# A change to a kernel

A Trainium2 kernel in raw Bass for eight cores. Each change is traced through the code before it is run; then its result is given, and at the end why.

## The reference

~~~python
import jax, jax.numpy as jnp
from jax import lax
import numpy as np
D_MODEL = 1024
BATCH = 2
SEQ = 8192
DEPTH = 1
HEAD_DIM = 128
ATT_HEADS = 4
DILATED_PAIRS = ((128, 1), (512, 4), (2048, 16))
N_DIL_GROUPS = len(DILATED_PAIRS)
Q_W = N_DIL_GROUPS * ATT_HEADS * HEAD_DIM
KV_W = ATT_HEADS * HEAD_DIM
POOL_WINDOWS = (2, 4, 8, 16)
N_POOL_GROUPS = len(POOL_WINDOWS)
POOL_GROUP_DIM = 128
POOL_W = N_POOL_GROUPS * POOL_GROUP_DIM
MIX_W = KV_W + POOL_W
IN_W = Q_W + 2 * KV_W + POOL_W
BLOCK = 128
ROT_DIM = HEAD_DIM // 4
ROT_HALF = ROT_DIM // 2
ROPE_THETA = 500000.0
N_MEM = 256
X_HEADS = 4
X_W = X_HEADS * HEAD_DIM
D_FF = ((8 * D_MODEL // 3 + 255) // 256) * 256
EPS = 1e-6
NEG_INF = -1e30
kernel_name = "hybrid_pool_dilated_attn_block"
def rms_norm(x, g):
    xf = x.astype(jnp.float32)
    y = xf * lax.rsqrt(jnp.mean(xf * xf, axis=-1, keepdims=True) + EPS)
    return (y * g.astype(jnp.float32)).astype(x.dtype)
def rope_partial(t, cos, sin):
    ex = tuple(range(2, t.ndim - 1))
    c = jnp.expand_dims(cos, ex)
    s = jnp.expand_dims(sin, ex)
    tr = t[..., :ROT_DIM].astype(jnp.float32)
    x1, x2 = tr[..., :ROT_HALF], tr[..., ROT_HALF:]
    rot = jnp.concatenate([x1 * c - x2 * s, x2 * c + x1 * s], axis=-1).astype(t.dtype)
    return jnp.concatenate([rot, t[..., ROT_DIM:]], axis=-1)
def dilated_branch(q, k, v, window, dilation):
    B, S, H, D = q.shape
    n_back = window // dilation
    L = S // dilation
    nb = -(-L // BLOCK)
    Lp = nb * BLOCK
    def to_sub(t):
        t = t.astype(jnp.float32).reshape(B, L, dilation, H, D).transpose(0, 2, 3, 1, 4)
        return jnp.pad(t, ((0, 0), (0, 0), (0, 0), (0, Lp - L), (0, 0)))
    def windows(t):
        tp = jnp.pad(t, ((0, 0), (0, 0), (0, 0), (BLOCK, 0), (0, 0)))
        tp = tp.reshape(B, dilation, H, nb + 1, BLOCK, D)
        return jnp.concatenate([tp[:, :, :, :-1], tp[:, :, :, 1:]], axis=4)
    qb = to_sub(q).reshape(B, dilation, H, nb, BLOCK, D)
    kw = windows(to_sub(k))
    vw = windows(to_sub(v))
    s = jnp.einsum('bdhnqc,bdhnkc->bdhnqk', qb, kw)
    qi = jnp.arange(BLOCK)[:, None]
    kj = jnp.arange(2 * BLOCK)[None, :]
    delta = qi + BLOCK - kj
    key_idx = jnp.arange(nb)[:, None, None] * BLOCK - BLOCK + kj[None]
    valid = (delta >= 0) & (delta <= n_back) & (key_idx >= 0)
    s = jnp.where(valid, s, NEG_INF)
    m = jnp.max(s, axis=-1)
    p = jnp.exp(s - m[..., None])
    l = jnp.sum(p, axis=-1)
    acc = jnp.einsum('bdhnqk,bdhnkc->bdhnqc', p, vw)
    acc = acc.reshape(B, dilation, H, Lp, D)[:, :, :, :L].transpose(0, 3, 1, 2, 4).reshape(B, S, H, D)
    m = m.reshape(B, dilation, H, Lp)[..., :L].transpose(0, 3, 1, 2).reshape(B, S, H)
    l = l.reshape(B, dilation, H, Lp)[..., :L].transpose(0, 3, 1, 2).reshape(B, S, H)
    return acc, m, l
def pool_mixer(u, pool_w, pool_scale):
    B, S, _ = u.shape
    uf = u.astype(jnp.float32).reshape(B, S, N_POOL_GROUPS, POOL_GROUP_DIM)
    c = jnp.cumsum(uf, axis=1)
    t = jnp.arange(S)
    outs = []
    for g, w in enumerate(POOL_WINDOWS):
        cg = c[:, :, g]
        shifted = jnp.pad(cg, ((0, 0), (w, 0), (0, 0)))[:, :S]
        count = jnp.minimum(t + 1, w).astype(jnp.float32)[None, :, None]
        outs.append((cg - shifted) / count - uf[:, :, g])
    d = jnp.stack(outs, axis=2).astype(u.dtype)
    y = jnp.einsum('bsgc,gce->bsge', d, pool_w).reshape(B, S, POOL_W)
    return y * pool_scale
def parallel_mixer(xn, cos, sin, w_in, q_norm_g, k_norm_g, pool_w, pool_scale, w_out):
    B, S, _ = xn.shape
    proj = xn @ w_in
    q, k, v, u = jnp.split(proj, [Q_W, Q_W + KV_W, Q_W + 2 * KV_W], axis=-1)
    q = q.reshape(B, S, N_DIL_GROUPS, ATT_HEADS, HEAD_DIM)
    k = k.reshape(B, S, ATT_HEADS, HEAD_DIM)
    v = v.reshape(B, S, ATT_HEADS, HEAD_DIM)
    q = rope_partial(rms_norm(q, q_norm_g), cos, sin) * (HEAD_DIM ** -0.5)
    k = rope_partial(rms_norm(k, k_norm_g), cos, sin)
    accs, ms, ls = [], [], []
    for g, (window, dilation) in enumerate(DILATED_PAIRS):
        a, m, l = dilated_branch(q[:, :, g], k, v, window, dilation)
        accs.append(a); ms.append(m); ls.append(l)
    ms = jnp.stack(ms)
    wts = jnp.exp(ms - jnp.max(ms, axis=0, keepdims=True))
    num = jnp.sum(wts[..., None] * jnp.stack(accs), axis=0)
    den = jnp.sum(wts * jnp.stack(ls), axis=0)
    attn = (num / den[..., None]).astype(xn.dtype).reshape(B, S, KV_W)
    pooled = pool_mixer(u, pool_w, pool_scale)
    return jnp.concatenate([attn, pooled], axis=-1) @ w_out
def memory_cross_attention(hn, mem_n, w_cq, w_ckv, cq_norm_g, ck_norm_g, w_co):
    B, S, _ = hn.shape
    M = mem_n.shape[1]
    q = (hn @ w_cq).reshape(B, S, X_HEADS, HEAD_DIM)
    k, v = jnp.split(mem_n @ w_ckv, 2, axis=-1)
    k = k.reshape(B, M, X_HEADS, HEAD_DIM)
    v = v.reshape(B, M, X_HEADS, HEAD_DIM)
    q = rms_norm(q, cq_norm_g).astype(jnp.float32) * (HEAD_DIM ** -0.5)
    k = rms_norm(k, ck_norm_g).astype(jnp.float32)
    p = jax.nn.softmax(jnp.einsum('bshd,bmhd->bhsm', q, k), axis=-1)
    o = jnp.einsum('bhsm,bmhd->bshd', p, v.astype(jnp.float32)).astype(hn.dtype)
    return o.reshape(B, S, X_W) @ w_co
def swiglu_ffn(hn, w_gate_up, w_down):
    g, u = jnp.split(hn @ w_gate_up, 2, axis=-1)
    return (jax.nn.silu(g) * u) @ w_down
def setup_inputs(seed: int = 0) -> dict:
    key = jax.random.key(seed)
    ks = jax.random.split(key, 24)
    f32 = jnp.float32
    def w(k, shape, fan_in):
        return jax.random.normal(k, shape, f32) * (fan_in ** -0.5)
    def gain(k, shape):
        return 1.0 + 0.02 * jax.random.normal(k, shape, f32)
    x = jax.random.normal(ks[0], (BATCH, SEQ, D_MODEL), f32)
    mem = jax.random.normal(ks[1], (BATCH, N_MEM, D_MODEL), f32)
    offset = jax.random.randint(ks[2], (BATCH, 1), 0, 4096, dtype=jnp.int32)
    positions = jnp.arange(SEQ, dtype=jnp.int32)[None, :] + offset
    return {
        "x": x,
        "mem": mem,
        "positions": positions,
        "mix_norm_g": gain(ks[3], (DEPTH, D_MODEL)),
        "w_in": w(ks[4], (DEPTH, D_MODEL, IN_W), D_MODEL),
        "q_norm_g": gain(ks[5], (DEPTH, HEAD_DIM)),
        "k_norm_g": gain(ks[6], (DEPTH, HEAD_DIM)),
        "pool_w": w(ks[7], (DEPTH, N_POOL_GROUPS, POOL_GROUP_DIM, POOL_GROUP_DIM), POOL_GROUP_DIM),
        "pool_scale": gain(ks[8], (DEPTH, POOL_W)),
        "w_out": w(ks[9], (DEPTH, MIX_W, D_MODEL), MIX_W),
        "cross_norm_g": gain(ks[10], (DEPTH, D_MODEL)),
        "mem_norm_g": gain(ks[11], (DEPTH, D_MODEL)),
        "w_cq": w(ks[12], (DEPTH, D_MODEL, X_W), D_MODEL),
        "w_ckv": w(ks[13], (DEPTH, D_MODEL, 2 * X_W), D_MODEL),
        "cq_norm_g": gain(ks[14], (DEPTH, HEAD_DIM)),
        "ck_norm_g": gain(ks[15], (DEPTH, HEAD_DIM)),
        "w_co": w(ks[16], (DEPTH, X_W, D_MODEL), X_W),
        "ffn_norm_g": gain(ks[17], (DEPTH, D_MODEL)),
        "w_gate_up": w(ks[18], (DEPTH, D_MODEL, 2 * D_FF), D_MODEL),
        "w_down": w(ks[19], (DEPTH, D_FF, D_MODEL), D_FF),
    }
def reference(x, mem, positions, mix_norm_g, w_in, q_norm_g, k_norm_g, pool_w, pool_scale, w_out,
              cross_norm_g, mem_norm_g, w_cq, w_ckv, cq_norm_g, ck_norm_g, w_co,
              ffn_norm_g, w_gate_up, w_down):
    inv_freq = ROPE_THETA ** (-jnp.arange(0, ROT_DIM, 2, dtype=jnp.float32) / ROT_DIM)
    ang = positions.astype(jnp.float32)[..., None] * inv_freq
    cos, sin = jnp.cos(ang), jnp.sin(ang)
    h = x
    for layer in range(DEPTH):
        h = h + parallel_mixer(rms_norm(h, mix_norm_g[layer]), cos, sin, w_in[layer],
                               q_norm_g[layer], k_norm_g[layer], pool_w[layer],
                               pool_scale[layer], w_out[layer])
        h = h + memory_cross_attention(rms_norm(h, cross_norm_g[layer]),
                                       rms_norm(mem, mem_norm_g[layer]), w_cq[layer],
                                       w_ckv[layer], cq_norm_g[layer], ck_norm_g[layer],
                                       w_co[layer])
        h = h + swiglu_ffn(rms_norm(h, ffn_norm_g[layer]), w_gate_up[layer], w_down[layer])
    return h
~~~

## The kernel

This version passes the check below. Parts that the changes do not touch are left out, as marked.

~~~python
import contextlib
import numpy as np
import concourse.bass as bass
import concourse.mybir as mybir
from concourse.bass_utils import run_bass_kernel_spmd
F32 = mybir.dt.float32
BF16 = mybir.dt.bfloat16
I32 = mybir.dt.int32
AF = mybir.ActivationFunctionType
ALU = mybir.AluOpType
EPOCH = 12000
NDMASEM = {"sp": 20, "pool": 6, "act": 8, "pe": 1, "dve": 1}
# ... lines 13 to 39 left out
class Prog:
    ENGS = ("pe", "act", "dve", "pool", "sp")
# ... lines 42 to 54 left out
        after = [k[1] for k in writes if isinstance(k, tuple) and k[0] == "~"]
# ... lines 56 to 92 left out
    def order(self):
# ... lines 94 to 143 left out
    def finalize_and_emit(self, final_wait_ops):
        nc = self.nc
        self.order()
# ... lines 147 to 151 left out
        with contextlib.ExitStack() as es:
# ... lines 153 to 176 left out
            def run_stream(e, eh):
# ... lines 178 to 201 left out
                if e == "sp":
# ... lines 203 to 207 left out
            with nc.Block() as block:
# ... lines 209 to 221 left out
                def _(eh):
                    run_stream("sp", eh)
            self.stats = stats
ARENA_BYTES = 207 * 1024
KB = 1024
C_CROSS, C_MEM, C_FFN, C_CQ, C_CK, C_MIX = 0, 8, 16, 24, 25, 26
C_CQS, C_EPS, C_HPI = 34, 35, 36
C_POS, C_INVF, C_ID, NCOL = 40, 72, 88, 216
SC = float(128.0 ** -0.5)
EPSV = 1e-6
def build_program():
    nc = bass.Bass("TRN2", target_bir_lowering=False)
    dt = lambda name, shape, dtp, kind="ExternalInput": nc.dram_tensor(name, shape, dtp, kind=kind).ap()
    xt_d = dt("xt", [32, 128, 1024], F32)
    xs_d = dt("xs", [32, 128, 1024], F32)
    xr_d = dt("xr", [4, 128, 4096], F32)
    mem_d = dt("memt", [128, 2048], F32)
    cols_d = dt("cols", [128, NCOL], F32)
# ... lines 240 to 252 stand in the diff
    v_dram = dt("v_scr", [4, 2 * TOK, 128], BF16, "Internal")
    es = contextlib.ExitStack()
    with es:
        arena = es.enter_context(nc.sbuf_tensor("arena", [128, ARENA_BYTES // 4], F32))
        psall = es.enter_context(nc.psum_tensor("psall", [128, 8 * 512], F32))
        psb = [psall[:, i * 512:(i + 1) * 512] for i in range(8)]
        P = Prog(nc)
        def view(off, nelem, dtp):
            off = int(round(off * KB)) if isinstance(off, float) else off
            sz = 2 if dtp == BF16 else 4
            assert off % 32 == 0, off
            nb = nelem * sz
            assert nb % 4 == 0 and off + nb <= ARENA_BYTES, (off, nb)
            v = arena[:, off // 4:(off + nb) // 4]
            if dtp != F32:
                v = v.bitcast(dtp)
            return v
        def ap2(v, p0, npart, col0, dims):
            pstride = v.ap[0][0]
            return bass.AP(v.tensor, v.offset + p0 * pstride + col0, [[pstride, npart]] + [list(d) for d in dims])
        def size(a):
            n = 1
            for d in list(a.ap)[1:]:
                n *= d[1]
            return n
        def nbytes(a):
            n = 4 if a.dtype != BF16 else 2
            for d in list(a.ap):
                n *= d[1]
            return n
        def MM(out, lhsT, rhs, start, stop, r, w):
            P.op("pe", lambda e: e.matmul(out, lhsT=lhsT, rhs=rhs, start=start, stop=stop), r, w, max(0.056, 0.003 + size(out) / 2400))
        def TR(out, in_, r, w):
            P.op("pe", lambda e: e.transpose(out=out, in_=in_, identity=ident), r, w, 0.057)
        def ACT(out, in_, func, r, w, bias=None, scale=None, acc=None):
            kw = {} if acc is None else {"accum_out": acc}
            if bias is not None:
                kw["bias"] = bias
            if scale is not None:
                kw["scale"] = scale
            P.op("act", lambda e: e.activation(out=out, in_=in_, func=func, **kw), r, w, 0.18 + 0.00085 * size(out))
# ... lines 294 to 298 left out
        def TS(eng, out, in0, s1, s2, op0, op1, r, w):
            c = dcost(eng, size(out), 0.0007)
            if op1 is None:
                P.op(eng, lambda e: e.tensor_scalar(out=out, in0=in0, scalar1=s1, scalar2=None, op0=op0), r, w, c)
            else:
                P.op(eng, lambda e: e.tensor_scalar(out=out, in0=in0, scalar1=s1, scalar2=s2, op0=op0, op1=op1), r, w, c)
# ... lines 305 to 311 left out
        def CP(eng, out, in_, r, w):
            if eng == "act":
                ACT(out, in_, AF.Copy, r, w)
            else:
                P.op(eng, lambda e: e.tensor_copy(out=out, in_=in_), r, w, dcost(eng, size(out), 0.0009))
        def MEMSET(eng, out, val, w):
            P.op(eng, lambda e: e.memset(out, val), (), w, 0.2)
        def DMA(q, out, in_, r, w, **kw):
            return P.dma(q, lambda e: e.dma_start(out=out, in_=in_, **kw), r, w, nbytes(in_))
        def WLOAD(out, in_, w, r=()):
            return P.dma("pool", lambda e: e.dma_start(out=out, in_=in_, max_dma_last_dim=4096), r, w, nbytes(in_))
        cols = view(0, C_POS, F32)
# ... lines 324 to 332 left out
        poolw = view(10 * KB, 512, BF16)
        stat = view(11 * KB, 256, F32)
        pooled = view(12 * KB, 4 * 2048, BF16)
        SLAB = [28 * KB + h * 20 * KB for h in range(4)]
        KT = [view(SLAB[h], 4096, BF16) for h in range(4)]
        QT = [[view(SLAB[h] + 8 * KB + g * 4 * KB, 2048, BF16) for g in range(3)] for h in range(4)]
        wch = [view(108 * KB + c * 8 * KB, 4096, BF16) for c in range(6)]
        xb = [view(156 * KB + i * 8 * KB, 4096, BF16) for i in range(3)]
        Z = 181 * KB + 256
        qs = [view(Z + i * 2 * KB, 1024, BF16) for i in range(3)]
        rt1 = [view(Z + 6 * KB + i * 2 * KB, 256, F32) for i in range(2)]
# ... lines 344 to 350 stand in the diff
        mk4 = view(203 * KB, 1024, BF16)
        mk1_0 = view(205 * KB, 1024, BF16)
        wst = [view(SLAB[i] + 8 * KB, 2048, F32) for i in range(4)]
        def over(keys):
            return [("~", k) for k in keys]
        def col(i, p0=0, n=128):
            return cols[p0:p0 + n, i:i + 1]
        CONSTS = ["cols"]
        def xs(T, kc):
            b = T // 4
            return xb[(b + 2) % 3][:, (T % 4) * 1024 + kc * 128:(T % 4) * 1024 + kc * 128 + 128]
# ... lines 362 to 368 stand in the diff
            i = (2 * load_w.order.index(c) + hf) % 4
            for k in range(4):
                kc = hf * 4 + k
                out = wch[c][:, kc * 512:(kc + 1) * 512]
                in_ = wst[i][:, k * 512:(k + 1) * 512]
                e = engs[k % len(engs)]
                if e == "act":
# ... lines 376 to 381 stand in the diff
            DMA("pool", o, xt_d[T0:T0 + n].rearrange("t p c -> p t c"), list(r),
                [("x", T0 + t) for t in range(n)] + [("~", ("x", T0 + t - 12)) for t in range(n)])
        posi = cload[:, C_POS:C_POS + 32].bitcast(I32)
        posf = view(21 * KB, 32, F32)
        invf = cload[:, C_INVF:C_INVF + 16]
        psc = view(22 * KB, 512, F32)
        pwf = view(24 * KB, 512, F32)
        DMA("sp", cload, cols_d, (), ["cload"])
        load_w(0, 0)
        load_x(0, 1)
        load_w(0, 1)
        load_x(1, 1)
        DMA("act", view(1 * KB, 256, F32), gain_d, (), ["gains0"])
        load_x(2, 1)
        load_x(3, 1)
        load_w(1, 0, r=[("ws", 0)])
        load_w(1, 1, r=[("ws", 1)])
# ... lines 399 to 401 left out
        CP("dve", cols, cload[:, 0:C_POS], ["cload"], ["cols", "eps"])
        CP("dve", ident, cload[:, C_ID:C_ID + 128], ["cload"], ["ident"])
# ... lines 404 to 406 left out
        CP("dve", posf, posi, ["cload"], ["posf"])
        TT("dve", ap2(ang, 0, 128, 0, [[16, 32], [1, 16]]), ap2(posf, 0, 128, 0, [[1, 32], [0, 16]]),
           ap2(invf, 0, 128, 0, [[0, 32], [1, 16]]), ALU.mult, ["posf", "cload"], ["ang"])
# ... lines 410 to 412 left out
        TS("dve", kf, ang, float(1.0 / (2 * np.pi)), RND, ALU.mult, ALU.add, ["ang"], ["kf"])
        TS("dve", kf, kf, RND, None, ALU.subtract, None, ["kf"], ["kf"])
        STT(ang, kf, -C1, ang, ALU.mult, ALU.add, ["kf", "ang"], ["ang"])
        STT(ang, kf, -C2, ang, ALU.mult, ALU.add, ["kf", "ang"], ["ang"])
        TS("dve", ang, ang, PI, -PI, ALU.min, ALU.max, ["ang"], ["ang"])
        STT(ang2, ang, -1.0, ang, ALU.mult, ALU.max, ["ang"], ["ang2"])
# ... lines 419 to 421 left out
        ACT(ap2(SS, 0, 128, 0, ss3), a3, AF.Sin, ["ang"], ["SS0"], scale=-1.0)
        ACT(cosT, ang2, AF.Sin, ["ang2", "cols"], ["cosT"], scale=-1.0, bias=col(C_HPI))
        scale_w(0, 0, ["dve", "act"])
        scale_w(0, 1, ["dve", "act"])
        TS("dve", cols[:, C_CQS:C_CQS + 1], cols[:, C_CQ:C_CQ + 1], SC, None, ALU.mult, None, ["cols"], ["cqs"])
        TS("dve", gk, gk, float(128.0 ** 0.5), None, ALU.mult, None, ["gains0"], ["gains"])
# ... lines 428 to 430 left out
        bankc = {"n": 0}
        pend = {}
        def at(slot, f):
            pend.setdefault(slot, []).append(f)
        def run_slot(slot):
            for f in pend.pop(slot, ()):
                f()
        NB = 5
        def unit(T, c):
            bk = bankc["n"] % NB
            bankc["n"] += 1
            for kc in range(8):
                MM(psb[bk], xs(T, kc), wch[c][:, kc * 512:(kc + 1) * 512], kc == 0, kc == 7,
                   [("x", T), ("w", c, kc)], [("ps", bk)])
            return bk
        ROW0 = 18
        rowb = [view(SLAB[i + 1] + 16 * KB, 1024, F32) for i in range(3)] + [view(202 * KB + 512, 1024, F32)]
        def row_i(T):
            return T % 3 if T < 20 else 3
        def load_row(T):
            DMA("sp", rowb[row_i(T)], xs_d[T], (), [("xrow", row_i(T))])
        def gunit(T):
            i = T % 8
            if T < ROW0:
                for kc in range(8):
                    MM(psb[7][:, 0:128], xs(T, kc), xs(T, kc), kc == 0, kc == 7, [("x", T)], [("ps", 7)])
                STT(junkD, psb[7][:, 0:128], 1.0 / D, ident, ALU.mult, ALU.mult, [("ps", 7), "ident"], [("s0", i)], acc=st(S0, i))
            else:
                j = row_i(T)
                ACT(rowb[j], rowb[j], AF.Square, [("xrow", j)], [("xrow", j), ("s0", i)], scale=float(D) ** -0.5, acc=st(S0, i))
            TS("dve", st(EP, i), st(S0, i), 128 * EPSV, 128 * EPSV * EPSV, ALU.mult, ALU.add, [("s0", i)], [("ep", i)])
            ACT(st(RR, i), st(S0, i), AF.Ln, [("s0", i), "eps"], [("rr", i)], bias=col(C_EPS))
            ACT(st(RR, i), st(RR, i), AF.Exp, [("rr", i)], [("rr", i)], scale=-0.5)
        qcnt = {"n": 0, "t": 0, "tr": 0, "c": 0}
        def qk_norm(slot, bk, j):
# ... lines 466 to 468 left out
            def f():
                ACT(sqb1[bi], psb[bk], AF.Square, [("ps", bk)], [("sqb", bi)])
                RED(st(SQ, si * 8 + j * 4, 4), sqb1[bi].rearrange("p (h d) -> p h d", h=4), [("sqb", bi)], [("ssq", si, j)])
            at(slot + 1, f)
        def qk_pair(slot, T, items):
# ... lines 474 to 480 left out
            def lnexp():
# ... lines 482 to 484 left out
                ACT(a, a, AF.Exp, [("rq", si)], [("rq", si)], scale=-0.5)
            def stts(j):
                bk, kind, g = items[j]
                gn = gq if kind == "q" else gk
                for h in range(4):
                    STT(q_[:, j * 512 + h * 128:j * 512 + (h + 1) * 128], psb[bk][:, h * 128:(h + 1) * 128],
                        st(RQ, si * 8 + j * 4 + h), gn, ALU.mult, ALU.mult, [("ps", bk), ("rq", si), "gains"], [("qs", qi, j, h)])
            qkeys = [("qs", qi, j, h) for j in range(len(items)) for h in range(4)]
            okeys = [("qs", qi, j, h) for j in range(2) for h in range(4)]
            def rope():
# ... lines 495 to 502 left out
                TT("pool", ap2(rt1[i], 0, 128, 0, t3), src, cc, ALU.mult, qkeys + ["cosT"], [("rt1", i)])
                TT("pool", ap2(rt2[i], 0, 128, 0, t3), swp, sn, ALU.mult, qkeys + ["SS0", "SS1"], [("rt2", i)])
                TT("pool", src, ap2(rt1[i], 0, 128, 0, t3), ap2(rt2[i], 0, 128, 0, t3), ALU.add,
                   [("rt1", i), ("rt2", i)], qkeys)
            def trs():
# ... lines 508 to 512 left out
                for j, (_, kind, g) in enumerate(items):
                    if j == 1 and T < 31:
                        at(slot + 6, lambda j=j: evac(j, b))
                    else:
                        evac(j, b)
            def evac(j, b):
                    pb = psb[b].bitcast(BF16)
                    kind, g = items[j][1:]
                    if kind == "k":
                        o = ap2(KT[0], 0, 128, T * 128, [[10 * KB, 4], [1, 128]])
                        i_ = ap2(pb, 0, 128, j * 512, [[128, 4], [1, 128]])
                        CP("dve", o, i_, [("ps", b)], [("KT", h, T) for h in range(4)])
                    else:
# ... lines 526 to 528 left out
                        CP("act" if j == 0 else "dve", o, i_, [("ps", b)],
                           [("QT", h, g, jt) for h in range(4)] + ([("~", k) for k in [("ws", i) for i in range(4)] + [("vst", i) for i in range(4, 8)] + [("xrow", i) for i in range(3)]] if jt < 4 else []))
            at(slot + 1, lnexp)
            for j in range(len(items)):
                at(slot + 2, lambda j=j: stts(j))
            at(slot + 2, rope)
            at(slot + 5, trs)
        def v_post(slot, T, bk):
            i = T % 8 if T < 16 else T % 4
            def f():
                ACT(vst[i], psb[bk], AF.Copy, [("ps", bk), ("rr", T % 8)], [("vst", i)], scale=st(RR, T % 8))
                DMA("act", v_dram[:, T * 128:(T + 1) * 128, :].rearrange("h t d -> t h d"),
                    vst[i].rearrange("p (h d) -> p h d", h=4), [("vst", i)], [("vd", T)])
            at(slot + 1, f)
        def u_post(slot, T, bk):
            i = T % 3
            def f():
                ACT(ust[i], psb[bk], AF.Copy, [("ps", bk), ("rr", T % 8)], [("ust", i)], scale=st(RR, T % 8))
            at(slot + 1, f)
            if T < 16:
                return
            def conv():
                first = T == 16
                ip = (T - 1) % 3
                for g in range(4):
                    o = psb[7][:, g * 128:(g + 1) * 128]
                    MM(o, ust[i][:, g * 128:(g + 1) * 128], Bm[:, (512 if first else 0) + g * 128:(512 if first else 0) + (g + 1) * 128],
                       True, False, [("ust", i), "Bm"], [("ps", 7)])
                    MM(ap2(psb[7], 0, 128, g * 128, [[8, 16]]), ust[ip][:, g * 128:(g + 1) * 128], Bedge[:, g * 16:(g + 1) * 16],
                       False, not first, [("ust", ip), "Bedge"], [("ps", 7)])
# ... lines 559 to 574 stand in the diff
        seq += [u for t in range(16, 20) for u in (("q0", t), ("q1", t))]
        seq += [("q2", t) for t in range(16, 20)] + [("u", t) for t in range(15, 20)]
        for t in range(20, 32):
            seq += [("v", t), ("q0", t), ("q1", t), ("q2", t), ("kq", t)] + ([("u", t)] if t < 28 else [])
        seq += [("u", t) for t in range(28, 32)]
        chunk = {"k": 0, "kq": 0, "v": 1, "u": 2, "q0": 3, "q1": 4, "q2": 5}
        both = ["dve", "act"]
        mixed = ["act", "dve", "act", "pool"]
        todo = {("v", 0): [lambda: scale_w(1, 0, both), lambda: scale_w(1, 1, both)],
                ("v", 1): [lambda: load_x(8, 2)], ("v", 3): [lambda: load_x(10, 2)], ("k", 6): [lambda: load_x(12, 4)], ("k", 9): [lambda: load_x(16, 4)],
                ("k", 8): [lambda: load_w(3, 0, r=[("x", 11)]), lambda: load_w(3, 1, r=[("x", 11)])],
                ("k", 11): [lambda: load_w(4, 0), lambda: load_w(4, 1)],
# ... lines 587 to 598 stand in the diff
        VB = [164 * KB, 124 * KB]
        wkeys = lambda cs: [("w", c, kc) for c in cs for kc in range(8)]
        vb_old = [[("x", T) for T in range(20, 28)], wkeys([2, 3, 4])]
        v16 = [view(VB[i], 4096, BF16) for i in range(2)]
        v4 = [view(VB[i] + 8 * KB, 2560, BF16) for i in range(2)]
# ... lines 604 to 607 left out
        rdt = [view(154 * KB, 512, F32), view(Z + 16 * KB, 512, F32)]
        wout = view(Z, 8192, BF16)
        stage1_small = [("qs", i, j, h) for i in range(3) for j in range(2) for h in range(4)] + [("rt1", i) for i in range(2)] + [("rt2", i) for i in range(2)] + \
                       [("vst", i) for i in range(4)] + [("ust", i) for i in range(3)]
        def load_v(h, part=None, r=()):
            i = h % 2
            old = over(vb_old[i]) if h < 2 else []
            vd = v_dram[h]
            dep = {0: range(28), 1: range(28, 32), None: range(32)}[part]
            allv = [("vd", T) for T in dep] + list(r)
# ... lines 618 to 621 left out
            if part is None:
                DMA("sp", o16, s16, allv, [("v16", i)] + old)
                DMA("sp", o4, s4, allv, [("v4", i)] + old)
                DMA("sp", o1, s1, allv, [("v1", i)] + old)
            elif part == 0:
                DMA("sp", o16[:, 0:1, :], s16[:, 0:1, :], allv, [("v16a", i)] + old)
                DMA("sp", o16[0:96, 1:2, :], s16[0:96, 1:2, :], allv, [("v16b", i)] + old)
                DMA("sp", o4[:, 0:4, :], s4[:, 0:4, :], allv, [("v4a", i)] + old)
                DMA("sp", o1[:, 0:13, :], s1[:, 0:13, :], allv, [("v1a", i)] + old)
            else:
                DMA("sp", o16[96:128, 1:2, :], s16[96:128, 1:2, :], allv + [("v16a", i), ("v16b", i)], [("v16", i)] + old)
                DMA("sp", o4[:, 4:5, :], s4[:, 4:5, :], allv + [("v4a", i)], [("v4", i)] + old)
                DMA("sp", o1[:, 13:17, :], s1[:, 13:17, :], allv + [("v1a", i)], [("v1", i)] + old)
        slot = 0
        seen = set()
        held = {}
        for kind, T in seq:
# ... lines 639 to 648 left out
            bk = unit(T, chunk[kind])
            if kind == "v":
                v_post(slot, T, bk)
            elif kind == "u":
                u_post(slot, T, bk)
            else:
                one = kind == "k" or (kind == "q2" and T < 20)
                qk_norm(slot, bk, 0 if kind in ("k", "q0", "q2") else 1)
                item = (bk, kind[0], int(kind[1]) if kind[0] == "q" else 0)
                if one:
                    qk_pair(slot, T, [item])
                elif kind in ("q0", "q2"):
                    held[T] = item
                else:
                    qk_pair(slot, T, [held[T], item])
            run_slot(slot)
            slot += 1
        load_v(0, 1)
        def late_loads():
            WLOAD(view(142 * KB, 3072, BF16), mask_d[:, 2304:5376], [("mk1", i) for i in (1, 2, 3)] + [("~", k) for k in wkeys([4, 5])])
            load_v(1, r=[("mk1", 1)])
        def wout_loads():
            for i in range(2):
                WLOAD(wout[:, i * 4096:(i + 1) * 4096], w_out_d[:, i * 4096:(i + 1) * 4096], [("wout", i)] + over(stage1_small),
# ... lines 673 to 675 left out
        def s_items(h, r4, g):
# ... lines 677 to 679 left out
            if g == 2:
                for m in range(4):
                    r = r4 + 4 * m
                    for hf in range(2):
                        c0 = r + 2048 * hf
                        out.append((m * 256 + hf * 128, 128, kt[:, c0:c0 + 16 * 127 + 1:16], QT[h][2][:, r * 128:(r + 1) * 128],
                                    v16[vi][:, hf * 2048 + r * 128: hf * 2048 + (r + 1) * 128], (m * 128, [[1, 128]])))
# ... lines 687 to 712 left out
        def S_stage(u):
# ... lines 714 to 716 left out
            for (pc, n, kst, qmv, _, _) in s_items(h, r4, g):
                b = sb + pc // 512
                MM(psb[b][:, pc % 512: pc % 512 + n], kst, qmv, True, True, rk, [("ps", b)])
# ... lines 720 to 729 left out
            TT("dve", o, o, mk, ALU.mult, [("pt", pi), mkey], [("pt", pi)])
        def PV_stage(u):
# ... lines 732 to 740 left out
            for n_, (pc, n, _, _, vt, (oc, od)) in enumerate(its):
                o = ap2(psb[nb_], 0, 128, oc, od)
                MM(o, vt, pt[:, pc:pc + n], first and n_ == 0, g == 0 and n_ == len(its) - 1, [vkey, ("pt", pi)], [("ps", nb_)])
            if g == 2:
                dens = [(ap2(pt, 0, 128, hf * 128, [[256, 4], [1, 128]]), 0, [[1, 512]]) for hf in range(2)]
# ... lines 746 to 751 left out
            for n_, (mv, oc, od) in enumerate(dens):
                MM(ap2(psb[db_], 0, 128, oc, od), ones, mv, first and n_ == 0, g == 0 and n_ == len(dens) - 1,
                   ["ones", ("pt", pi)], [("ps", db_)])
        def fin(c):
            h, r4 = c // 4, c % 4
# ... lines 757 to 763 stand in the diff
               [("ps", nb_), ("rd", c % 2)], [("attnT", h, r4)] + ([("~", k) for k in wkeys([0, 1])] if c == 0 else []))
        hT = view(28 * KB, 4 * 4096, F32)
        slabkeys = lambda h: [("KT", h, T) for T in range(32)] + [("QT", h, g, j) for g in range(3) for j in range(16)]
        def load_h(tb):
            old = {0: [0], 1: [0, 1], 2: [1, 2], 3: [2, 3]}[tb]
            DMA("sp", hT[:, tb * 4096:(tb + 1) * 4096], xr_d[tb], (),
                [("hT", oc, tb) for oc in range(8)] + over(k for s in old for k in slabkeys(s)) + over(["memf"] if tb == 2 else []))
# ... lines 771 to 777 left out
        for u in range(n_u + LAG):
            run_slot(slot)
            slot += 1
# ... lines 781 to 783 left out
            if v >= 0:
# ... lines 785 to 792 left out
                if r4 == 3 and g == 0:
# ... lines 794 to 797 left out
                    if h == 2:
                        DMA("sp", memf, mem_d, (), ["memf"] + over(slabkeys(1)))
                        for i in range(2):
                            WLOAD(wckv[:, i * 4096:(i + 1) * 4096], w_ckv_d[:, i * 4096:(i + 1) * 4096],
                                  [("wckv", i)] + over(vkeys(0)))
                        load_h(1)
                    if h == 3:
                        WLOAD(wcq, w_cq_d, ["wcq"] + over(slabkeys(3)))
                        load_h(3)
                        WLOAD(wco, w_co_d, ["wco"] + over(slabkeys(3)))
# ... lines 808 to 810 left out
        rsf = [view(6 * KB, 512, F32), view(162 * KB, 512, F32), view(Z + 18 * KB, 512, F32), view(Z + 16 * KB, 512, F32)]
# ... lines 812 to 817 left out
        vc = view(204 * KB, 2 * 512, BF16)
        sqb = [view(2 * KB + i * KB, 512, BF16) for i in range(2)]
        sdr = view(10 * KB, 512, F32)
        Pc = [view(156 * KB + i * 2 * KB, 1024, BF16) for i in range(2)]
        rdn = view(160 * KB, 512, F32)
# ... lines 823 to 829 stand in the diff
        old_sdr = over(["poolw"] + [(n_, i) for n_ in ("s0", "ep", "rr") for i in range(8)] +
                       [("rq", i) for i in range(4)] + [("ssq", i, j) for i in range(4) for j in range(2)])
        old_hn = [over(vkeys(1)), over(vkeys(1))]
        old_q = over(vkeys(1) + [("mk1", i) for i in (1, 2, 3)])
        old_oc = over(["memn", ("rd", 0)] + [("mk1", i) for i in (1, 2, 3)])
# ... lines 835 to 841 left out
        def rms_steps(src, srckey, dst, dstkey, gcol0, bank, width=512, extra=()):
# ... lines 843 to 852 left out
            def pool_sq(n):
                kc = on_pool[n]
                if n == 0:
                    TT("pool", C_, src(kc), src(kc), ALU.mult, [srckey(kc)], [("rsf", 2)] + old_rsf[2])
                else:
                    TT("pool", E_, src(kc), src(kc), ALU.mult, [srckey(kc)], [("rsf", 3)] + old_rsf[3])
# ... lines 859 to 865 left out
            def m_():
                TT("dve", rsq[:, 0:width], A, C_, ALU.add, [("rsf", 0), ("rsf", 2)], ["rsq"] + old_rsq)
                MM(psb[bank][:, 0:width], ones, rsq[:, 0:width], True, True, ["rsq", "ones"], [("ps", bank)])
            for kc in range(8):
                def h_(kc=kc):
                    STT(dst(kc), src(kc), col(gcol0 + kc), rsd[:, 0:width], ALU.mult, ALU.mult,
                        [srckey(kc), "rsd", "cols"], [dstkey(kc)] + list(extra))
                sc.append(h_)
            def g_():
                d = rsd[:, 0:width]
                ACT(d, psb[bank][:, 0:width], AF.Ln, [("ps", bank), "eps"], ["rsd"] + old_rsd, bias=col(C_EPS), scale=1.0 / D)
                ACT(d, d, AF.Exp, ["rsd"], ["rsd"], scale=-0.5)
# ... lines 878 to 882 left out
        def O_units(tb):
            def f(oc):
                bank = ubank()
                for kc in range(8):
                    src, skeys = mix_src(kc, tb)
                    MM(psb[bank], wout[:, kc * 1024 + oc * 128: kc * 1024 + oc * 128 + 128], src, kc == 0, kc == 7,
# ... lines 889 to 891 left out
        def C_units(tb):
            oct_ = ocT[tb % 2]
            def f(oc):
                bank = ubank()
                for kc in range(4):
                    MM(psb[bank], wco[:, kc * 1024 + oc * 128: kc * 1024 + oc * 128 + 128], oct_[:, kc * 512:(kc + 1) * 512],
# ... lines 898 to 904 left out
        def F_steps(tb, bank):
            t2 = tb % 2
            return rms_steps(lambda kc: hv(kc, tb), lambda kc: ("hT", kc, tb),
                             lambda kc: hnh[:, kc * 1024 + t2 * 512: kc * 1024 + t2 * 512 + 512],
                             lambda kc: ("hnh", kc, t2), C_FFN, bank,
                             extra=over(("attnT", h, r) for h in range(4) for r in range(4)) if tb < 2 else ())
        def norm_tail(bank, w, gcol, gkey, out, outkeys, i):
            sb = psb[DENB][:, 0:w]
            MM(sb, ones, sqb[i][:, 0:w], True, True, [("sq", i), "ones"], [("ps", DENB)])
            d = sdr[:, 0:w]
            ACT(d, sb, AF.Ln, [("ps", DENB), "eps"], ["sdr"] + old_sdr, bias=col(C_EPS), scale=1.0 / 128)
            ACT(d, d, AF.Exp, ["sdr"], ["sdr"], scale=-0.5)
            STT(out, psb[bank][:, 0:w], col(gcol), d, ALU.mult, ALU.mult, [("ps", bank), "sdr", gkey], outkeys)
        sqn = {"n": 0}
        def sq_of(bank, w):
            i = sqn["n"] % 2
            sqn["n"] += 1
            ACT(sqb[i][:, 0:w], psb[bank][:, 0:w], AF.Square, [("ps", bank)], [("sq", i)] + old_sq)
            return i
        def Q_steps(tb):
            h_, q_ = hn[tb % 2], qcT[tb % 2]
            held = {}
            def a(hh):
                bank = ubank()
                for kc in range(8):
                    MM(psb[bank], wcq[:, kc * 512 + hh * 128: kc * 512 + hh * 128 + 128], h_[:, kc * 512:(kc + 1) * 512],
# ... lines 931 to 936 left out
        def X_steps(tb):
            q_, o_ = qcT[tb % 2], ocT[tb % 2]
            def a(hh):
                for mt in range(2):
                    MM(psb[4 + mt], kcT[:, hh * 256 + mt * 128: hh * 256 + mt * 128 + 128], q_[:, hh * 512:(hh + 1) * 512], True, True,
                       [("kcT", hh), ("qcT", hh, tb % 2)], [("ps", 4 + mt)])
                ACT(Pc[hh % 2], psall[:, 4 * 512:6 * 512], AF.Exp, [("ps", 4), ("ps", 5)], [("pc", hh % 2)] + over(("pt", i) for i in range(4)))
            def b(hh):
                pc, pk = Pc[hh % 2], ("pc", hh % 2)
                for mt in range(2):
                    MM(psb[NUMB], vc[:, mt * 512 + hh * 128: mt * 512 + hh * 128 + 128], pc[:, mt * 512:(mt + 1) * 512], mt == 0, mt == 1,
                       [("vc", mt), pk], [("ps", NUMB)])
                for mt in range(2):
                    MM(psb[DENB], ones, pc[:, mt * 512:(mt + 1) * 512], mt == 0, mt == 1, ["ones", pk], [("ps", DENB)])
                ACT(rdn, psb[DENB], AF.Ln, [("ps", DENB)], ["rdn"] + over(("pt", i) for i in range(4)))
                ACT(rdn, rdn, AF.Exp, ["rdn"], ["rdn"], scale=-1.0)
                TT("dve", o_[:, hh * 512:(hh + 1) * 512], psb[NUMB], rdn, ALU.mult, [("ps", NUMB), "rdn"],
# ... lines 954 to 961 left out
        def mem_norm_steps():
            return rms_steps(lambda kc: memf[:, kc * 256:(kc + 1) * 256], lambda kc: "memf", lambda kc: memn[:, kc * 256:(kc + 1) * 256],
                             lambda kc: "memn", C_MEM, SUMB, width=256,
                             extra=over(wkeys([5])))
        def mem_kv_steps():
            held = {}
            def a(hh):
                bank = ubank()
                for kc in range(8):
                    MM(psb[bank][:, 0:256], wckv[:, kc * 1024 + hh * 128: kc * 1024 + hh * 128 + 128], memn[:, kc * 256:(kc + 1) * 256],
                       kc == 0, kc == 7, [("wckv", kc // 4), "memn"], [("ps", bank)])
                held[hh] = (bank, sq_of(bank, 256))
            def b(hh):
                bank, i = held[hh]
                norm_tail(bank, 256, C_CK, "cols", kcT[:, hh * 256:(hh + 1) * 256], [("kcT", hh)] + over(["mk16", "mk4"]), i)
            def v(mt):
                bank = ubank()
                for kc in range(8):
                    MM(psb[bank], memn[:, kc * 256 + mt * 128: kc * 256 + mt * 128 + 128], wckv[:, kc * 1024 + 512: kc * 1024 + 1024],
                       kc == 0, kc == 7, [("wckv", kc // 4), "memn"], [("ps", bank)])
                CP("act", vc[:, mt * 512:(mt + 1) * 512], psb[bank], [("ps", bank)], [("vc", mt)] + over(["mk4", ("mk1", 0)]))
# ... lines 983 to 996 left out
        actv = [view(164 * KB + 2 * f * KB if f < 8 else Z + 2 * (f - 8) * KB if f < 16 else 140 * KB + 2 * (f - 16) * KB, 1024, BF16)
                for f in range(22)]
        qoc = [(n_, h, i) for n_ in ("qcT", "ocT") for h in range(4) for i in range(2)]
        act_old = [over([("wckv", 0), ("wckv", 1)]) if f < 8 else over([("wout", 0), ("wout", 1)]) if f < 16 else over(qoc)
# ... lines 1001 to 1003 left out
        sgb = [view(Z + 16 * KB, 512, F32), view(162 * KB, 512, F32)]
# ... lines 1005 to 1018 left out
        def issue_load(k):
            kind, half, idx = tasks[k]
            wi = tbuf[k]
            if kind == "gu":
                WLOAD(wgu[wi], w_gu_d[idx], [("wgu", wi)] + over(("pooled", j) for j in range(16)))
            else:
                WLOAD(wdn[wi], w_d_d[idx], [("wdn", wi)] + over([("hn", kc, i) for kc in range(8) for i in range(2)] if wi == 0 else
# ... lines 1026 to 1048 left out
        def do_gu(half, fg, wi):
            for fl in range(2):
                f = fg * 2 + fl
                for t2 in range(2):
# ... lines 1053 to 1055 left out
                    for kc in range(8):
                        MM(psb[gb], wgu[wi][:, kc * 512 + fl * 128: kc * 512 + fl * 128 + 128],
                           hnh[:, kc * 1024 + t2 * 512: kc * 1024 + t2 * 512 + 512], kc == 0, kc == 7,
                           [("wgu", wi), ("hnh", kc, t2)], [("ps", gb)])
                    for kc in range(8):
                        MM(psb[ubk], wgu[wi][:, kc * 512 + 256 + fl * 128: kc * 512 + 256 + fl * 128 + 128],
# ... lines 1062 to 1064 left out
                    ACT(sg, psb[gb], AF.Silu, [("ps", gb)], [("sg", n % 2)] + over([("rsf", 1), ("rsf", 3), ("rd", 1)] + [("pt", i) for i in range(4)] + stage1_small))
                    TT("dve", actv[f][:, t2 * 512:(t2 + 1) * 512], sg, psb[ubk], ALU.mult,
                       [("sg", n % 2), ("ps", ubk)], [("actT", f, t2)] + act_old[f])
                    stt_["n"] += 1
        def do_dn(half, og, wi):
            for ol in range(2):
                oc = og * 2 + ol
                for t2 in range(2):
# ... lines 1073 to 1075 left out
                    for f in range(22):
                        MM(psb[bank], wdn[wi][:, f * 256 + ol * 128: f * 256 + ol * 128 + 128],
# ... lines 1078 to 1080 left out
                    TT("dve", o_, psb[bank], hv(oc, tb), ALU.add, [("ps", bank), ("hT", oc, tb)],
                       [("ost", on % 3)] + over([("pc", 0), ("pc", 1), "rdn"]))
                    final_ops.append(DMA("sp", outT_v[:, oc, tb * 512:(tb + 1) * 512], o_, [("ost", on % 3)], ()))
# ... lines 1084 to 1100 left out
def _tile_w(w, ncols_group):
    K, N = w.shape
    kc = K // 128
    ng = N // ncols_group
    t = w.reshape(kc, 128, ng, ncols_group).transpose(2, 1, 0, 3).reshape(ng, 128, kc * ncols_group)
    return np.ascontiguousarray(t)
def _order(n):
    return np.arange(n).reshape(n // 16, 4, 4).transpose(2, 1, 0).reshape(n)
def _tables(first):
# ... lines 1110 to 1137 left out
    for kt in range(5):
        n = np.arange(64) if 1 <= kt <= 3 else (np.arange(32) + 32 if kt == 0 else np.arange(32))
        q = (4 * n[None, :] + mm).reshape(-1)
        m4[:, place[kt]:place[kt] + q.size] = ok(q) * (halo if kt == 0 else f32(1.0))
    m1 = np.zeros((128, 4096), f32)
    for r4 in range(4):
        for kt in range(17):
            n = np.arange(16) if 1 <= kt <= 15 else (np.arange(8) + 8 if kt == 0 else np.arange(8))
            q = (16 * n[None, :] + r4 + 4 * mm).reshape(-1)
# ... lines 1147 to 1155 left out
    return bm, np.concatenate([m16, m4, m1], axis=1)
_NC_CACHE = {}
def kernel(x, mem, positions, mix_norm_g, w_in, q_norm_g, k_norm_g, pool_w, pool_scale, w_out,
           cross_norm_g, mem_norm_g, w_cq, w_ckv, cq_norm_g, ck_norm_g, w_co, ffn_norm_g, w_gate_up, w_down):
    f32 = np.float32
    x = np.asarray(x, f32)
    mem = np.asarray(mem, f32)
    positions = np.asarray(positions, np.int32)
# ... lines 1164 to 1171 stand in the diff
    w_co_t = _tile_w(np.asarray(w_co, f32)[0], 1024)[0]
    wgu = np.asarray(w_gate_up, f32)[0]
    gate_t = _tile_w(wgu[:, :DFF], 256)
    up_t = _tile_w(wgu[:, DFF:], 256)
    w_gu_t = np.ascontiguousarray(
        np.concatenate([gate_t.reshape(11, 128, 8, 256), up_t.reshape(11, 128, 8, 256)], axis=3).reshape(11, 128, 4096))
    w_d_t = _tile_w(np.asarray(w_down, f32)[0], 256)
    pool_w_t = np.ascontiguousarray(np.asarray(pool_w, f32)[0].transpose(1, 0, 2).reshape(128, 512))
    pool_s_b = np.ascontiguousarray(np.repeat(np.asarray(pool_scale, f32).reshape(1, 512), 128, axis=0))
    cols = np.zeros((128, NCOL), f32)
    def colmat(v):
        v = np.asarray(v, f32).reshape(-1)
        return v.reshape(-1, 128).T
    cols[:, C_MIX:C_MIX + 8] = colmat(mix_norm_g)
    cols[:, C_CROSS:C_CROSS + 8] = colmat(cross_norm_g)
    cols[:, C_MEM:C_MEM + 8] = colmat(mem_norm_g)
    cols[:, C_FFN:C_FFN + 8] = colmat(ffn_norm_g)
    cols[:, C_CQ] = np.asarray(cq_norm_g, f32).reshape(-1)
    cols[:, C_CK] = np.asarray(ck_norm_g, f32).reshape(-1)
    gains = np.concatenate([np.repeat(np.asarray(k_norm_g, f32).reshape(1, 128), 128, axis=0),
                            np.repeat(np.asarray(q_norm_g, f32).reshape(1, 128), 128, axis=0)], axis=1)
    inv_freq = (500000.0 ** (-np.arange(0, 32, 2, dtype=np.float32) / np.float32(32))).astype(f32)
    cols[:, C_EPS] = EPSV
    cols[:, C_HPI] = PI / 2
    cols[:, C_INVF:C_INVF + 16] = inv_freq[None, :]
    cols[:, C_ID:C_ID + 128] = np.eye(128, dtype=f32)
    tabs = {True: _tables(True), False: _tables(False)}
    in_maps = []
    for c in range(N_CORES):
# ... lines 1201 to 1209 left out
        xt = np.ascontiguousarray(xa.reshape(32, 128, 8, 128).transpose(0, 3, 2, 1).reshape(32, 128, 1024))
        xr = np.ascontiguousarray(xa[HALO:][_order(TOK)].reshape(4, 512, 8, 128).transpose(0, 3, 2, 1).reshape(4, 128, 4096))
        memt = np.ascontiguousarray(mem[b].reshape(256, 8, 128).transpose(2, 1, 0).reshape(128, 2048))
        bm, masks = tabs[s0 == 0]
        ccols = cols.copy()
# ... lines 1215 to 1221 stand in the diff
        _NC_CACHE["nc"] = build_program()
    nc = _NC_CACHE["nc"]
    res = run_bass_kernel_spmd(nc, in_maps, core_ids=list(range(N_CORES)))
    DBG["res"] = res
    out = np.empty((B, S, D), f32)
# ... lines 1227 to 1231 left out
~~~

## The check

Each version is built for the chip and then run in the instruction-level simulator with its race detector on. The run must end, and the outputs must be finite and agree with the reference within bounds. A version can fail by a data race, a semaphore race, a deadlock, NaN or inf, wrong values, a read of memory that it has not written, or a refusal by the build. The simulator fills memory that was never written with NaN and refuses most reads of bytes that still belong to an earlier tile. The race detector takes semaphore waits and drains, with what follows from them, as order. Queue order serves between TensorE's matmuls and transposes, except in the row-tile case below; on another engine it does not order a compute instruction's write after an earlier compute instruction's read, whatever the distance. It also counts as data races, when nothing orders them, two engines on one PSUM bank and 32-partition quadrant, reads included; two matmuls from different row tiles of one tiling mode into one bank and quadrant; and two Pool instructions in which different Q7 cores both read or both write the same 16 partitions, the cores being counted from each operand's start partition. A wait on an engine's compute instruction covers its earlier compute instructions. Most reads of SBUF or PSUM bytes last written under another tensor's name are refused, padding included.

## Change 1, to the kernel above

~~~diff
--- before.py
+++ after.py
@@ -240,13 +240,14 @@
     gain_d = dt("gains", [128, 256], F32)
     bm_d = dt("bm", [128, 1152], F32)
     mask_d = dt("masks", [128, 256 + 1024 + 4096], F32)
-    w_in_d = dt("w_in_t", [6, 2, 128, 2048], F32)
+    w_in_d = dt("w_in_t", [5, 2, 128, 2048], F32)
     w_out_d = dt("w_out_t", [128, 8192], F32)
     w_cq_d = dt("w_cq_t", [128, 4096], F32)
     w_ckv_d = dt("w_ckv_t", [128, 8192], F32)
     w_co_d = dt("w_co_t", [128, 4096], F32)
     w_gu_d = dt("w_gu_t", [11, 128, 4096], F32)
     w_d_d = dt("w_d_t", [4, 128, 22 * 256], F32)
+    w_ut_d = dt("w_u_t", [128, 4096], F32)
     pw_d = dt("pool_w_t", [128, 512], F32)
     psc_d = dt("pool_s_b", [128, 512], F32)
     outT = dt("outT", [D, TOK], F32, "ExternalOutput")
@@ -344,7 +345,6 @@
         rt2 = [view(Z + 7 * KB + i * 2 * KB, 256, F32) for i in range(2)]
         vst = [view(Z + 10 * KB + i * KB if i < 4 else SLAB[0] + 12 * KB + i * KB, 512, BF16) for i in range(8)]
         ust = [view(Z + 14 * KB + i * KB, 512, BF16) for i in range(3)]
-        dst = [view(Z + 17 * KB + i * KB, 512, BF16) for i in range(2)]
         sqb1 = [view(Z + 19 * KB + i * KB, 512, BF16) for i in range(2)]
         junkD = view(Z + 21 * KB, 128, BF16)
         mk16 = view(202 * KB + 512, 256, BF16)
@@ -362,7 +362,7 @@
         def load_w(c, hf, r=()):
             n = 2 * load_w.order.index(c) + hf
             i = n % 4
-            DMA("sp", wst[i], w_in_d[c, hf], list(r), [("ws", i)])
+            DMA("sp", wst[i], w_in_d[c - (c > 2), hf], list(r), [("ws", i)])
             return i
         load_w.order = [0, 1, 3, 4, 5, 2]
         def scale_w(c, hf, engs):
@@ -376,6 +376,18 @@
                     ACT(out, in_, AF.Copy, [("ws", i), "cols"], [("w", c, kc)], scale=col(C_MIX + kc))
                 else:
                     TS(e, out, in_, col(C_MIX + kc), None, ALU.mult, None, [("ws", i), "cols"], [("w", c, kc)])
+        w_ut = view(SLAB[2] + 8 * KB, 4096, BF16)
+        def fold_u(kc, e):
+            bk = bankc["n"] % NB
+            bankc["n"] += 1
+            for g in range(4):
+                MM(psb[bk][:, g * 128:(g + 1) * 128], w_ut[:, g * 1024 + kc * 128:g * 1024 + (kc + 1) * 128],
+                   poolw[:, g * 128:(g + 1) * 128], g == 0, g == 3, [("ws", 2), "poolw"], [("ps", bk)])
+            out = wch[2][:, kc * 512:(kc + 1) * 512]
+            if e == "act":
+                ACT(out, psb[bk], AF.Copy, [("ps", bk), "cols"], [("w", 2, kc)], scale=col(C_MIX + kc))
+            else:
+                TS(e, out, psb[bk], col(C_MIX + kc), None, ALU.mult, None, [("ps", bk), "cols"], [("w", 2, kc)])
         def load_x(T0, n, r=()):
             b = T0 // 4
             o = xb[(b + 2) % 3][:, (T0 % 4) * 1024:(T0 % 4 + n) * 1024].rearrange("p (t c) -> p t c", t=n)
@@ -559,16 +571,10 @@
                     if first:
                         MM(ap2(psb[7], 0, 128, g * 128, [[8, 16]]), ust[i][:, g * 128:(g + 1) * 128], Bedge[:, 64 + g * 16:64 + (g + 1) * 16],
                            False, True, [("ust", i), "Bedge"], [("ps", 7)])
-                CP("act", dst[T % 2], psb[7], [("ps", 7)], [("dst", T % 2)])
-            def pmm():
-                for g in range(4):
-                    MM(psb[7][:, g * 128:(g + 1) * 128], poolw[:, g * 128:(g + 1) * 128], dst[T % 2][:, g * 128:(g + 1) * 128],
-                       True, True, ["poolw", ("dst", T % 2)], [("ps", 7)])
                 o = ap2(pooled, 0, 128, (T - 16) * 8, [[2048, 4], [128, 16], [1, 8]])
                 old = ["ang", "ang2", "kf", "cload", "posf", "psc", "pwf"] if T == 16 else []
                 ACT(o, ap2(psb[7], 0, 128, 0, [[128, 4], [8, 16], [1, 8]]), AF.Copy, [("ps", 7)], [("pooled", T - 16)] + old)
             at(slot + 2, conv)
-            at(slot + 3, pmm)
         seq = [("k", t) for t in range(4)] + [("v", t) for t in range(4)]
         seq += [u for t in range(4, 16) for u in (("k", t), ("v", t))]
         seq += [u for t in range(16, 20) for u in (("v", t), ("k", t))]
@@ -587,12 +593,12 @@
                 ("k", 12): [lambda: scale_w(3, 0, mixed)], ("k", 13): [lambda: scale_w(3, 1, mixed)],
                 ("k", 14): [lambda: load_w(5, 0), lambda: load_w(5, 1), lambda: DMA("sp", psc, psc_d, (), ["psc"]),
                             lambda: DMA("sp", pwf, pw_d, (), ["pwf"])],
-                ("k", 16): [lambda: scale_w(4, 0, both), lambda: scale_w(4, 1, both), lambda: load_w(2, 0), lambda: load_w(2, 1)],
+                ("k", 16): [lambda: scale_w(4, 0, both), lambda: scale_w(4, 1, both), lambda: WLOAD(w_ut, w_ut_d, [("ws", 2)])],
                 ("v", 18): [lambda: scale_w(5, 0, mixed), lambda: scale_w(5, 1, mixed),
                             lambda: TT("dve", poolw, pwf, psc, ALU.mult, ["pwf", "psc"], ["poolw"])],
                 ("q0", 16): [lambda: load_x(20, 4), lambda: WLOAD(view(2 * KB, 1024, BF16), bm_d[:, 0:1024], ["Bm"]),
                              lambda: WLOAD(Bedge, bm_d[:, 1024:1152], ["Bedge"]),
-                             lambda: scale_w(2, 0, both), lambda: scale_w(2, 1, both)],
+                             lambda: [fold_u(kc, both[kc % 2]) for kc in range(8)]],
                 ("v", 20): [lambda: load_x(24, 4)],
                 ("v", 31): [lambda: WLOAD(view(202 * KB + 512, 2304, BF16), mask_d[:, 0:2304], ["mk16", "mk4", ("mk1", 0)] + over([("xrow", 3)]))],
                 ("v", 24): [lambda: load_x(28, 4)], ("v", 29): [lambda: load_v(0, 0)]}
@@ -757,7 +763,7 @@
             nb_, db_ = 4 + c % 2, 6 + c % 2
             rd = rdt[c % 2]
             old = [("~", k) for k in (wkeys([5]) if c == 0 else
-                                      [("ust", i) for i in range(3)] + [("dst", i) for i in range(2)] if c == 1 else [])]
+                                      [("ust", i) for i in range(3)] if c == 1 else [])]
             ACT(rd, psb[db_], AF.Ln, [("ps", db_)], [("rd", c % 2)] + old)
             ACT(rd, rd, AF.Exp, [("rd", c % 2)], [("rd", c % 2)], scale=-1.0)
             TT("dve", attnT[:, h * 2048 + r4 * 512:h * 2048 + (r4 + 1) * 512], psb[nb_], rd, ALU.mult,
@@ -823,7 +829,7 @@
         hnh = view(108 * KB, 8 * 1024, BF16)
         old_rsq = over(["SS0", "SS1"])
         old_rsf = [old_rsq, over([("pt", i) for i in range(4)] + [("sg", 1)]),
-                   over([("sqb", i) for i in range(2)] + [("dst", i) for i in range(2)]),
+                   over([("sqb", i) for i in range(2)]),
                    over([("rd", 1), ("sg", 0)] + stage1_small)]
         old_rsd = over(["cosT"])
         old_sq = over(["Bm"])
@@ -1164,8 +1170,9 @@
     B, S, _ = x.shape
     cpb = S // TOK
     w_in0 = np.asarray(w_in, f32)[0]
-    order = [(1536, 2048), (2048, 2560), (2560, 3072), (0, 512), (512, 1024), (1024, 1536)]
+    order = [(1536, 2048), (2048, 2560), (0, 512), (512, 1024), (1024, 1536)]
     w_in_t = np.ascontiguousarray(np.stack([_tile_w(w_in0[:, a:b], 512)[0].reshape(128, 2, 2048).transpose(1, 0, 2) for a, b in order]))
+    w_u_t = np.ascontiguousarray(w_in0[:, 2560:3072].reshape(1024, 4, 128).transpose(2, 1, 0).reshape(128, 4096))
     w_out_t = _tile_w(np.asarray(w_out, f32)[0], 1024)[0]
     w_cq_t = _tile_w(np.asarray(w_cq, f32)[0], 512)[0]
     w_ckv_t = _tile_w(np.asarray(w_ckv, f32)[0], 1024)[0]
@@ -1215,7 +1222,7 @@
         ccols[:, C_POS:C_POS + 32] = np.ascontiguousarray(pp.reshape(32, 128).T).view(f32)
         in_maps.append({
             "xt": xt, "xs": np.ascontiguousarray(xa.reshape(32, 128, 1024)), "xr": xr, "memt": memt, "cols": ccols, "gains": gains, "bm": bm, "masks": masks,
-            "w_in_t": w_in_t, "w_out_t": w_out_t, "w_cq_t": w_cq_t, "w_ckv_t": w_ckv_t, "w_co_t": w_co_t,
+            "w_in_t": w_in_t, "w_u_t": w_u_t, "w_out_t": w_out_t, "w_cq_t": w_cq_t, "w_ckv_t": w_ckv_t, "w_co_t": w_co_t,
             "w_gu_t": w_gu_t, "w_d_t": w_d_t, "pool_w_t": pool_w_t, "pool_s_b": pool_s_b,
         })
     if "nc" not in _NC_CACHE:
~~~

### Trace

1. Inventory of the diff.
 - `w_in_d` shrinks to 5 chunks; new DRAM input `w_ut_d` [128, 4096] F32.
 - `dst` views (Z+17 KB, Z+18 KB) removed.
 - `load_w` indexes `w_in_d[c - (c > 2), hf]`.
 - New `w_ut` view at SLAB[2]+8 KB, 4096 bf16; new `fold_u(kc, e)`: banks from `bankc`, 4 matmuls, one scaled copy into `wch[2]`.
 - `conv` loses the copy to `dst`; `pmm` is removed; the `pooled` write follows the convolution on `psb[7]`.
 - `("k",16)`: `load_w(2,*)` becomes `WLOAD(w_ut, w_ut_d, [("ws", 2)])`.
 - `("q0",16)`: `scale_w(2,*)` becomes eight `fold_u` calls.
 - `fin` and `old_rsf[2]` drop the `dst` keys.
 - Host: `order` drops the u range; `w_u_t` is built and passed.

2. Chunk indices. c = 0, 1, 3, 4, 5 give DRAM rows 0, 1, 2, 3, 4. Host rows are k, v, q0, q1, q2, and `chunk` gives q0 to 3, q1 to 4, q2 to 5. Row 2 is (0, 512), which is q0. No `load_w(2, ...)` call remains, and the largest index, for c = 5, is 4. Consistent.

3. Host layout of `w_u_t`. `reshape(1024,4,128).transpose(2,1,0)` is [c, g, d], flattened to column g*1024+d. `fold_u` takes lhsT columns g*1024+kc*128 onward, [128 c, 128 d], and rhs `poolw[:, g*128:...]`, [128 c, 128 e]. The product is [d, e] = W_u[d, c] P[c, e], times the row gain `col(C_MIX + kc)`. It lands in `wch[2][:, kc*512 + g*128 + e]`, which `unit` reads as its moving operand. `poolw` already includes `psc` per e.

4. Is the algebra of the mixer preserved? Before: `psb[7]` held [c, t], then poolw.T @ dst gave [e, t]. Now `ust` holds [t, e], and `ust.T @ Bm` gives [e, t]. The pool matrix and the per-token scale act on different axes and the window is linear in t, so the results agree apart from rounding. The pattern [[128,4],[8,16],[1,8]] that reads `psb[7]` is unchanged.

5. Space and aliases of `w_ut`. It takes 4096*2 = 8192 bytes from SLAB[2]+8 KB to +16 KB, exactly `wst[2]` (2048*4 bytes). The `rowb` view in that slab starts at +16 KB. Slots in load order: c=4 is position 3, n = 6, 7, slots 2 and 3. `scale_w(4, 0, both)`, the reader of slot 2, is listed before the `WLOAD` in the same `("k",16)` entry, so the key ("ws", 2) orders the overwrite after it. The later QT evacuation carries ("~", ("ws", i)) for jt < 4, covering the fold reads. The load casts F32 to bf16 on the Pool queue, where the Trainium skill page "DMA: Bandwidth & Descriptors" puts casts.

6. Is `poolw` written before use? The TT is at `("v",18)`, before `("q0",16)` in `seq`; its key is read by `fold_u`. `pwf` and `psc` are loaded at `("k",14)`. Written under its own key before the first read.

7. Accumulate flags in `fold_u`: start only at g = 0, then disjoint columns without start. The skill page "PSUM — Partial Sum Buffer" says the first clears the bank's bits over the quadrants written, and later matmuls overwrite where the bit is clear. Columns 128..511 are therefore overwritten. Output is 128 partitions by 128 fp32, within one bank. DVE and ACT read PSUM and write bf16 to SBUF, both legal.

8. `dst` removal. `rd` 1 covers Z+16 to Z+18 KB and still names the `ust` keys; `rsf[2]` covers Z+18 to Z+20 KB and still names `sqb`. No remaining writer uses the `dst` bytes under a dropped key. The `psb[7]` write and read now sit in one closure, ordered by ("ps", 7).

9. Banks taken by `fold_u`. It does `bk = bankc["n"] % NB; bankc["n"] += 1` with NB = 5. Eight calls from n give n%5, ..., (n+7)%5, so all of banks 0..4 are written, three of them twice. Does any of the five still hold an unread result?

10. Trace around `("q0",16)`, at slot s. The sequence before it ends `("v",19)` at s-2, `("k",19)` at s-1. For `("k",19)`: `unit` fills bank (n-1)%5. `qk_norm(s-1, bk, 0)` defers the Square of `psb[bk]` to slot s; `qk_pair` defers `lnexp` to s and `stts`, which reads `psb[bk]`, to s+1. After its own `run_slot(s-1)`, neither reader of that bank has been recorded.

11. The dispatch of `todo` is in omitted lines 639 to 648, ahead of `bk = unit(...)`. If it calls the lambdas there, the folds are recorded before both readers. If it used `at(slot, ...)`, they would still precede `stts` at s+1. Calls with offset 4 hit this bank: (n+4)%5 = (n-1)%5. Bank example: n%5 = 0 puts K tile 19 in bank 4; fold kc=4 writes bank 4.

12. Could the keys hold the fold back? ("ps", bk) orders a write after accesses already recorded. At the fold only the `unit` matmuls of `("k",19)` are recorded, plus older uses. The fold is ordered as a later write, and the subsequent Square and STT are ordered after the fold. Dependencies follow recorded order, so no race appears: the readers cleanly get the wrong contents.

13. Consequence for K tile 19. Square and `stts` read folded u weights where xn·W_k was expected. The old `scale_w(2, ...)` went SBUF to SBUF and took no bank, so this clobber is new. RMS scaling keeps the numbers finite. KT for all four heads at columns 19*128 to 20*128 is then computed from weights, on every core. `v19` was read in slot s-1 and is intact; `k18` finished its STTs at s-1. Transposes take their bank by hidden lines, so nothing is claimed there.

14. Size of the effect. Those 128 keys serve group 0 queries of tiles 19 and 20, group 1 queries up to 512 tokens on, and group 2 queries up to 2048 on. For tiles 19 and 20 around half of group 0's keys are replaced by unrelated vectors. Attention averages over about 387 keys, so the output deviation there may be a few percent; the check's exact bound is not printed, which leaves some doubt.

15. Weighing. Layout, aliasing, accumulation flags and lifetimes of removed buffers close. The bank rotation does not: eight folds over five banks overwrite the pending K tile 19 on every schedule, in an ordered and finite way. The forecast is wrong values, with residual chance that the bound absorbs an error confined to one key tile.

Verdict before the run: it gives wrong values (chance of passing: 21 in 100).

### Result

The version produced NaN or inf.

~~~text
NonfiniteError: dt.float32@psall_set:[[4096, 128], [1, 1024]]_acted has 14 nonfinite elements, 0.01068115234375%
~~~

## Trying a fix

Steps 9 to 13 found the clobbered bank; only "finite" fails. The Square scales K tile 19 by folded weights (about 1/32), then `("q1", 16)` refills that bank before `stts`. Keys grow about 32 times; likely Exp overflows in 14 of 128*1024 elements, 0.01068115234375%. Folds need a bank outside the rotation.

~~~diff
--- before.py
+++ after.py
@@ -379,6 +379,5 @@
         w_ut = view(SLAB[2] + 8 * KB, 4096, BF16)
         def fold_u(kc, e):
-            bk = bankc["n"] % NB
-            bankc["n"] += 1
+            bk = 7
             for g in range(4):
                 MM(psb[bk][:, g * 128:(g + 1) * 128], w_ut[:, g * 1024 + kc * 128:g * 1024 + (kc + 1) * 128],
~~~

The folds leave banks 0 to 4 and no longer advance `bankc`, so K tile 19 survives until `stts`. The printed users of `psb[7]` at this stage, `gunit` and `conv`, each write and read it inside one closure, as `fold_u` does, so the key ("ps", 7) keeps them apart. All eight folds now queue on one bank, in order. The risk left is a holder of bank 7 in left-out lines or a second fault behind this one; a pass is likely. Chance of passing: 87 in 100.

The patched version passed the check.

The run bears out the clobbered bank. The left-out dispatch at lines 639 to 648 and the exp stay inferred; the patched version was not run on a chip. "only "finite" fails" is too narrow: step 13's "Square and `stts` read folded u weights" fails too, as `stts` reads q1. The patch cures the fault and keeps the fold. It gives up overlapping one fold's matmuls with the previous fold's copy.

## Why change 1 failed

The rule is the code's own: a rotating bank must not return before its deferred readers have been recorded. Before the change `scale_w(2, ...)` took no bank, so with five banks and one `unit` per slot K tile 19 kept its bank until `stts`. The wrong order is an enforced one, so a chip would compute the same wrong keys (not run).

The trace in hindsight. Steps 9 to 12 found the overwritten bank correctly. Step 13 went wrong: "Square and `stts` read folded u weights", and "RMS scaling keeps the numbers finite". It assumed that both readers see the same contents, so its KT "computed from weights" is wrong too: `stts` fills that tile from q1 projections, scaled by the norm of the weights. Step 10 had already put Square in slot s and `stts` in s+1, but the count stopped at the eighth fold. Carried on, it gives `q0` bank (n+8)%5 and `q1` bank (n+9)%5 = (n-1)%5, and the loop calls `unit` before `run_slot(slot)`. Comparing the size of the folded weights with that of the projections then makes an overflow in the exp likely. Step 14's few percent and step 15's "finite" fall with it. The run of the patched version showed no second fault.

To carry over. When added work draws from a rotating PSUM bank counter, carry the count past the added calls to every deferred reader still pending, and check that a norm and the data it scales come from the same bank contents before calling the result finite.
